# A change to a kernel

A Trainium2 kernel in raw Bass. Each change is traced through the code before it is run; then its result is given, and at the end why.

## The inputs

From the reference program:

~~~python
D_MODEL = 1024
BATCH = 1
SEQ = 512
DEPTH = 2
DEC_BATCH = 8
DEC_SEQ = 8
PAST_LEN = 2048
PAGE_SIZE = 128
HEAD_DIM = 64
A_HEADS = 8
A_KV_HEADS = 2
IDX_HEADS = 8
IDX_DIM = 64
TOPK_MAX = 256
B_HEADS = 8
C_HEADS = 8
C_KV_HEADS = 4
D_FF = 4 * D_MODEL
ROPE_THETA = 10000.0
NORM_EPS = 1e-6
SUBLN_EPS = 1e-5
Q_BLOCK = 128
A_Q_W = A_HEADS * HEAD_DIM
A_KV_W = A_KV_HEADS * HEAD_DIM
IDX_Q_W = IDX_HEADS * IDX_DIM
B_W = B_HEADS * HEAD_DIM
AB_SECTIONS = (A_Q_W, A_KV_W, A_KV_W, IDX_Q_W, IDX_DIM, IDX_HEADS, B_W, B_W, B_W)
AB_IN_W = A_Q_W + 2 * A_KV_W + IDX_Q_W + IDX_DIM + IDX_HEADS + 3 * B_W
AB_OUT_W = A_Q_W + B_W
C_Q_W = C_HEADS * 2 * HEAD_DIM
C_KV_W = C_KV_HEADS * 2 * HEAD_DIM
C_IN_W = C_Q_W + 2 * C_KV_W
kernel_name = 'hybrid_dsa_stickbreak_diffattn_step'
~~~

The reference program's inputs, by name, type and shape:

~~~text
x_prompt: float32 [1, 512, 1024]
x_sample: float32 [8, 8, 1024]
cache_a_k: float32 [1, 160, 128, 2, 64]
cache_a_v: float32 [1, 160, 128, 2, 64]
cache_a_kidx: float32 [1, 160, 128, 64]
cache_b_k: float32 [1, 160, 128, 8, 64]
cache_b_v: float32 [1, 160, 128, 8, 64]
cache_c_k: float32 [1, 160, 128, 4, 128]
cache_c_v: float32 [1, 160, 128, 4, 128]
page_table: int32 [8, 16]
norm_mix_pre: float32 [2, 1024]
norm_mix_post: float32 [2, 1024]
norm_ffn_pre: float32 [2, 1024]
norm_ffn_post: float32 [2, 1024]
w_in_ab: float32 [1, 1024, 2888]
w_out_ab: float32 [1, 1024, 1024]
w_in_c: float32 [1, 1024, 2048]
w_out_c: float32 [1, 1024, 1024]
c_lambda_q1: float32 [1, 64]
c_lambda_k1: float32 [1, 64]
c_lambda_q2: float32 [1, 64]
c_lambda_k2: float32 [1, 64]
c_subln: float32 [1, 128]
w_up: float32 [2, 1024, 4096]
w_down: float32 [2, 4096, 1024]
~~~

## The kernel

This version passes the check below. Parts that the changes do not touch are left out, as marked.

~~~python
import math
from contextlib import ExitStack
import concourse.bass as bass
import numpy as np
from concourse import mybir
F32 = mybir.dt.float32
I32 = mybir.dt.int32
ALU = mybir.AluOpType
ACT = mybir.ActivationFunctionType
AX = mybir.AxisListType
ds = bass.ds
P = 128
D = 1024
KD = D // P
SEQ = 512
NB, NQ = 8, 8
NS = NB * NQ
T = SEQ + NS
TH = T // 2
PAGES = 16
GP = 4
HD = 64
# ... lines 23 to 31 left out
IW = HALF + NS
# ... lines 33 to 35 left out
RING = 4
G_AB = 0
# ... lines 38 to 45 left out
O_AB = 0
# ... lines 47 to 63 left out
def constants():
# ... lines 65 to 76 left out
    inv = (10000.0 ** (-np.arange(32) / 32)).astype(np.float32)
    pos = np.concatenate([np.arange(SEQ), np.tile(np.arange(KEYS, KEYS + NQ), NB)]).astype(np.float32)
    ang = (pos[None, :] * inv[np.arange(P) % 32][:, None]).astype(np.float32)
    put("cos", np.cos(ang))
    put("sin", np.sin(ang))
# ... lines 82 to 85 left out
    kb, kq = np.arange(NS)[None, :] // NQ, np.arange(NS)[None, :] % NQ
    put("mask_i", np.where((rh == 1) & (kb == rb) & (kq <= rq), 0.0, -BIG))
    pe_, po = (q // 16) % 2, (q // 8) % 2
    put("mask_b", np.concatenate([np.where((kb == 2 * p + pe_) & (kq < rq), 0.0, -BIG) for p in range(NB // 2)], axis=1))
    put("mask_c", np.concatenate([np.where((kb == b) & (kq <= rq), 0.0, -BIG) for b in range(NB)], axis=1))
    put("expand", (np.arange(8)[:, None] == (np.arange(P)[None, :] // 8) % 8) * 1.0)
    put("qmask", (rq == kq) * 1.0)
# ... lines 93 to 100 left out
    put("coef", np.concatenate([comp == 0, -1.0 * (comp == 1)], axis=1) * 1.0)
# ... lines 102 to 104 left out
def trunk(nc, x_t, weights, w_v_ab, w_v_c, gains, subln, lambdas, const, pages, kidx, kv_ab, kv_c,
          y_t, ak_t, ik_t, bk_t, v_ab, ck_t, v_c):
    with ExitStack() as ctx:
# ... lines 108 to 111 left out
        n_phys = kidx.shape[0]
        cst = sb("cst", CW)
        C = {n: cst[:, COFF[n]:COFF[n] + w] for n, w in CONST}
# ... lines 115 to 117 left out
        hs = sb("hs", KD * T)[:].rearrange("p (c t) -> p c t", c=KD)
        wr0 = sb("wring", RING * D)
# ... lines 120 to 122 left out
        arena = sb("arena", 33768)
# ... lines 124 to 127 left out
        def area(start, width):
            return arena[:, start:start + width]
        U = area(0, 32 * T).rearrange("p (c t) -> p c t", c=32)
        FB0 = 32 * T
        fb = area(FB0, KD * T).rearrange("p (c t) -> p c t", c=KD)
        RNG0 = 23528
        KVR = 4
        GW = GP * 640
        kv_ring = area(RNG0, KVR * GW).rearrange("p (s x) -> p s x", s=KVR)
        norm0 = sb("norm", 4 * T)
        sqs = norm0[:, 0:2 * T].rearrange("p (s t) -> p s t", s=2)
# ... lines 139 to 146 stand in the diff
        vt0 = 18 * T
        vt = area(vt0, 5 * VW).rearrange("p (t w) -> p t w", t=5)
        per0 = vt0 + 5 * VW
# ... lines 150 to 156 stand in the diff
        trc = vc0 + 5 * 512
        wvc = area(trc, KD * 512).rearrange("p (k w) -> p k w", k=KD)
        ps = [ctx.enter_context(nc.psum_tensor(f"ps{i}", [P, 1024], F32)) for i in range(4)]
        loads, loads0 = sem("loads"), sem("loads0")
        x_landed = [sem(f"x_landed{i}") for i in range(KD // 2)]
        acc_ready, stat_done, sqx_ready = sem("acc_ready"), sem("stat_done"), sem("sqx_ready")
        sq0_ready, sq0_used = sem("sq0_ready"), sem("sq0_used")
        wv_landed = sem("wv_landed")
# ... lines 165 to 167 left out
        rot_done, rope_done = sem("rot_done"), sem("rope_done")
# ... lines 169 to 177 left out
        kv_landed = [sem(f"kv_landed{i}") for i in range(KVR)]
        kv_free = [sem(f"kv_free{i}") for i in range(KVR)]
# ... lines 180 to 185 left out
        iw_a, iw_b = sem("iw_a"), sem("iw_b")
        i_staged, i_qk, i_relu, i_add = sem("i_staged"), sem("i_qk"), sem("i_relu"), sem("i_add")
        ik_stored = sem("ik_stored")
        PH = {"I": {n: sem(f"pI_{n}") for n in ("qk", "read", "soft")}}
        for kind in ("AB", "C"):
            PH[kind] = {n: sem(f"p{kind}_{n}") for n in
                        ("qk", "read", "max", "exp", "soft", "turned", "turn_out", "pv", "out")}
        SM = {}
        for kind in ("ab", "c"):
            SM[kind] = {n: sem(f"s{kind}_{n}") for n in
                        ("staged", "qk", "out_a", "out_b", "max", "prob", "sp1", "sp2", "sp3", "prob_b", "turned",
# ... lines 197 to 203 left out
        sp_c = area(trc + 9216, 2048).rearrange("p (r x) -> p r x", r=2)
        dg_c = area(trc + 9216 + 2048, 256).rearrange("p (r x) -> p r x", r=2)
        tp_c = area(trc + 9216 + 2304, 1024).rearrange("p (r x) -> p r x", r=2)
        st_c = small[:, 32:48].rearrange("p (r x) -> p r x", r=2)
        mx_c = small[:, 48:64].rearrange("p (r x) -> p r x", r=2)
        assert trc + 9216 + 3328 + 1024 <= RNG0
        UNITS_C, STEPS_C = 32, 36
        def unit_ab(t):
            body, (r, i) = t % 16 // 8, UNITS_OF["C"][t % 8]
            c = 2 * body + r
            if t < UNITS_A:
                return AQ + c, AK, 0, c, i, t % 2, (i + 1) * P
            return BQ + c, BK + c, P + c * P, 4 + c, i, t % 2, (i + 1) * P
# ... lines 217 to 228 left out
        s_a = area(tr0, KPAD)
        z_b = area(tr0 + KPAD, KPAD)
        e_b = area(tr0 + 2 * KPAD, KPAD)
        pt_a = norm0[:, 0:KPAD]
        pt_b = area(0, KPAD)
        om = area(KPAD, 384)
        dg_a = [area(KPAD + 384, 256), area(tr0 + 3 * KPAD + 640, 256)]
        assert KPAD + 640 <= N_I * T
        qz0 = area(tr0 + 3 * KPAD, 640)
        assert tr0 + 3 * KPAD + 896 <= RNG0
        qz_a = qz0[:, 0:128].rearrange("p (e x) -> p e x", e=2)
        qz_b = qz0[:, 128:384].rearrange("p (e x) -> p e x", e=2)
        sel_e = qz0[:, 384:640].rearrange("p (h e x) -> p h e x", h=2, e=2)
        mx_a = small[:, 48:53]
        s_c = area(trc, 2 * KPAD).rearrange("p (e x) -> p e x", e=2)
        pt_c = area(trc + 2 * KPAD, 2 * KPAD).rearrange("p (e x) -> p e x", e=2)
        qz_c = area(trc + 4 * KPAD + 256, 256).rearrange("p (e x) -> p e x", e=2)
# ... lines 246 to 253 stand in the diff
        assert N_I * T + 6 * IW + 512 <= vt0
        wz = area(ti + 2 * IW + 512, 256).rearrange("p (b x) -> p b x", b=NB)
        w2 = area(ti + 2 * IW + 768, NS)
# ... lines 257 to 263 stand in the diff
        assert SEL_AT[4] <= 4 * T
        selw = area(KPAD + 640, 64)
        eq_p, cum_p, out_p = (area(512 * j, 512) for j in range(3))
        assert KPAD + 704 <= N_I * T
        cnt, sgn, kk, thr_b, keep_f, above, rest = (selw[:, 4 * j:4 * j + 4] for j in range(7))
        init_s = selw[:, 40:41]
# ... lines 270 to 272 left out
        def load_index_keys(eng, p, s, h, landed_sem):
            for g in range(PAGES // 2):
                t = p * 2 * PAGES + s * PAGES + h * 8 + g
                page = eng.value_load(ptab[0:1, t:t + 1], min_val=0, max_val=n_phys - 1)
                eng.dma_start(kx[s][64 * h:64 * h + 64, p * 1024 + g * P:p * 1024 + (g + 1) * P],
                              kidx[ds(page, 1)].rearrange("o d t -> (o d) t")).then_inc(landed_sem, 16)
        def load_slot(eng, slot, source, width, v, at, n):
# ... lines 280 to 284 left out
            eng.wait_ge(kv_free[slot], n * 4 + 4)
            eng.sem_inc(slot_free, 1)
            for pp, page in enumerate(pages_of):
                eng.dma_start(kv_ring[:, slot, pp * width:(pp + 1) * width],
                              source[v, ds(page, 1)].rearrange("o p x -> (o p) x")).then_inc(kv_landed[slot], 16)
# ... lines 290 to 309 left out
        def _(sp):
# ... lines 311 to 319 left out
            sp.dma_start(wv, w_v_ab).then_inc(wv_landed, 16)
# ... lines 321 to 327 left out
            sp.dma_start(wvc, w_v_c).then_inc(wv_landed, 16)
# ... lines 329 to 333 left out
            sp.wait_ge(ik_stored, 16)
        @block.gpsimd
        def _(pool):
            def stream(g0, g1):
                def block(g, slot):
                    pool.wait_ge(w_used, g - (RING - 1))
                    src = weights[g] if isinstance(g, int) else weights[ds(g, 1)].rearrange("o p x -> (o p) x")
                    pool.dma_start(wring[:, slot], src.rearrange("p (k m) -> p k m", k=KD)).then_inc(w_landed[slot], 16)
# ... lines 342 to 353 left out
            for j in range(AK + 1 - AQ):
                pool.wait_ge(rope_read, j + 1)
                x = qk[:, AQ + j]
                pool.tensor_tensor(x, x, C["cos"], ALU.mult)
                pool.tensor_tensor(sqs[:, j % 2], sqs[:, j % 2], C["sin"], ALU.mult)
                pool.drain()
                pool.tensor_tensor(x, x, sqs[:, j % 2], ALU.add).then_inc(rope_done, 1)
# ... lines 361 to 368 left out
        def halves(t):
            return t[:].rearrange("p (h x) -> p h x", h=2)[:, :, 0:TH]
        def two(ap):
            return ap.rearrange("p (h x) -> p h x", h=2)
        @block.tensor
        def _(pe):
# ... lines 375 to 389 left out
            def output(g, o, gstat, ostat, inp, sub, static, h0=None):
# ... lines 391 to 393 left out
                for b in range(sub):
                    slot = (gstat + b) % RING
                    pe.wait_ge(w_landed[slot], landed(g, gstat, b))
                    for k in range(KD):
                        if h0 is not None:
                            pe.wait_ge(h_ready, h0 + k + 1)
                        for h in range(2):
                            mm = pe.matmul(out[:, h * 512:h * 512 + TH], wring[:, slot, k], inp[:, b * KD + k, h * TH:(h + 1) * TH],
# ... lines 402 to 407 left out
            def dense(g0, o0, n_out, inp, sub=1, peel=0, after=None, h0=None):
                per = 4 if sub == 1 else 2
                rounds = (n_out - peel) // per
                left = n_out - peel - rounds * per
                def straight(j0, j1):
                    for j in range(j0, j1):
                        output(g0 + j * sub, o0 + j, g0 + j * sub, o0 + j, inp, sub, True, h0 if j == 0 else None)
                        if after:
                            after(j, j, True)
                straight(0, peel)
                if rounds == 0:
                    straight(peel, n_out)
                    return
                with pe.Fori(0, rounds) as i:
                    for j in range(peel, peel + per):
                        output((i, per * sub), i * per + (o0 + j), g0 + j * sub, o0 + j, inp, sub, False)
                        if after:
                            after(i * per + j, j, False)
                straight(n_out - left, n_out)
            def rotate(o0, r0, src):
                def rot(j, jstat, static):
                    if static and jstat == 0:
                        return
                    pe.wait_ge(dense_out, j + o0)
                    if not static or r0 + jstat >= 2:
                        pe.wait_ge(rope_done, j + (r0 - 1))
                    for h in range(2):
                        mm = pe.matmul(ps[2][:, h * 512:h * 512 + TH], C["rot"],
                                       src[:, jstat - 1, h * TH:(h + 1) * TH] if static
                                       else src[:, ds(j - 1, 1), h * TH:(h + 1) * TH].rearrange("p o t -> p (o t)"),
                                       start=True, stop=True)
                    mm.then_inc(rot_done, 1)
                return rot
            def token_major(v0, w, width, landed_n):
                pe.wait_ge(wv_landed, landed_n)
                for t in range(5):
                    m = P if t < 4 else NS
# ... lines 445 to 447 left out
                    for k in range(KD):
                        mm = pe.matmul(out[0:m, 0:512], hs[:, k, t * P:t * P + m], w[:, k, 0:512],
                                       start=(k == 0), stop=(k == KD - 1))
                    if width > 512:
                        for k in range(KD):
                            mm = pe.matmul(out[0:m, 512:width], hs[:, k, t * P:t * P + m], w[:, k, 512:width],
                                           start=(k == 0), stop=(k == KD - 1))
                    mm.then_inc(vtok_ready, 1)
            def i_prompt(k):
                chunk, i = UNITS_I[k]
                w = (i + 1) * P
                if k >= 2:
                    pe.wait_ge(PH["I"]["read"], k - 1)
                for s in range(2):
                    rows = slice(64 * s, 64 * s + 64)
                    pe.matmul(ps[k % 2][:, s * 512:s * 512 + w], qk[rows, IQ + chunk, i * P:(i + 1) * P],
# ... lines 464 to 469 stand in the diff
                        pe.wait_ge(kidx_landed_pool[p], 16 * PAGES)
                if b:
                    pe.wait_ge(i_relu, b)
                q = qz8[s][:, p]
                for h in range(2):
                    pe.matmul(ps[2][:, h * 512:(h + 1) * 512], q, kx[s][:, p * 1024 + h * 512:p * 1024 + (h + 1) * 512], start=True, stop=True)
                pe.matmul(ps[3][:, 0:NS], q, qk[:, IK, SEQ:T], start=True, stop=True).then_inc(i_qk, 1)
# ... lines 477 to 504 stand in the diff
                    for p in range(NB // 2):
                        mm = pe.matmul(t[32 * p:32 * p + 32, lo:lo + w], wz[:, 2 * p + s], relu8[2 * p + s][:, at:at + w],
                                       start=(s == 0), stop=(s == 1))
                        if n == 2 and s == 1:
                            mm.then_inc(i_add, 1)
            pe.wait_ge(PH["I"]["read"], len(UNITS_I))
            def rotate_a(j, jstat, static):
# ... lines 512 to 516 left out
                pe.wait_ge(dense_out, N_I + c + 1)
                if c >= 2:
                    pe.wait_ge(rope_read, c - 1)
                for h in range(2):
                    mm = pe.matmul(ps[2 + c % 2][:, h * 512:h * 512 + TH], C["rot"], qk[:, AQ + c, h * TH:(h + 1) * TH],
                                   start=True, stop=True)
                mm.then_inc(rot_done, 1)
            dense(G_AB + N_I, O_AB + N_I, N_AB - N_I, hs, peel=N_AB - N_I, after=rotate_a)
# ... lines 525 to 531 stand in the diff
            ph, sm = PH["AB"], SM["ab"]
            def q_scores(t):
                qc_, kc_, vc_, oc_, i, u, w = unit_ab(t)
                if t:
                    pe.wait_ge(ph["read"], t)
                for s in range(2):
                    rows = slice(64 * s, 64 * s + 64)
                    mm = pe.matmul(ps[0][:, s * 512:s * 512 + w], qk[rows, qc_, i * P:(i + 1) * P], qk[rows, kc_, 0:w],
                                   start=True, stop=(t < UNITS_A))
                    if t < UNITS_A:
                        mm.then_inc(ph["qk"], 1)
                if t >= UNITS_A:
                    for s in range(2):
                        pe.matmul(ps[0][:, s * 512 + i * P:s * 512 + w], C["ident"], C["strict"],
                                  start=False, stop=True).then_inc(ph["qk"], 1)
            def q_turn(t, s):
# ... lines 548 to 552 left out
                for j in range(i + 1):
# ... lines 554 to 556 left out
                    else:
                        mm = pe.transpose(ps[1][:, j * P:(j + 1) * P], tile, C["ident"])
                mm.then_inc(ph["turned"], 1)
            def q_sums(t):
# ... lines 561 to 564 left out
                for j in range(i + 1):
                    for s in range(2):
                        mm = pe.matmul(ps[1][64 * s:64 * s + 64, 512:640], vt[:, j, vc_ + 64 * s:vc_ + 64 * s + 64],
# ... lines 568 to 570 left out
            def key_group(p, g, e):
                if g == 4:
                    return qk[:, AK, SEQ:T], [qk[:, BK + c, SEQ:T] for c in range(4)]
                slot = 2 * (g % 2) + e
                pe.wait_ge(kv_landed[slot], uses_k0(p) * 64 + 64 * (g // 2 + 1))
                keys = kv_ring[:, slot].rearrange("p (n x) -> p n x", n=GP)
                return keys[:, :, 0:P], [keys[:, :, P * (c + 1):P * (c + 2)] for c in range(4)]
            def keys_a(p, g):
                w = 512 if g < 4 else NS
# ... lines 580 to 585 left out
                for e in range(2):
                    ka, kb = key_group(p, g, e)
                    for o in range(2):
                        r = 64 * e + 32 * o
                        pe.matmul(ps[2][r:r + 32, 0:w], qz_a[:, e, 32 * o:32 * o + 32], ka, start=False, stop=True).then_inc(sm["qk"], 1)
            def keys_b(p, g):
                w = 512 if g < 4 else NS
                if p * 5 + g:
                    pe.wait_ge(sm["out_b"], p * 5 + g)
                for e in range(2):
                    ka, kb = key_group(p, g, e)
                    for c in ((2, 3, 0, 1), (0, 1, 2, 3))[e]:
                        mm = pe.matmul(ps[2][32 * c:32 * c + 32, 512:512 + w], qz_b[:, e, 32 * c:32 * c + 32], kb[c],
                                       start=(e == 0), stop=(e == 1))
                        if g < 4:
                            mm.then_inc(kv_free[2 * (g % 2) + e], 1)
# ... lines 602 to 615 left out
            def values(p, g):
# ... lines 617 to 622 left out
                for e in range(2):
                    slot = 2 * (g % 2) + e
                    if g < 4:
                        pe.wait_ge(kv_landed[slot], uses_v0(p) * 64 + 64 * (g // 2 + 1))
                    for pp in range(4 if g < 4 else 1):
# ... lines 628 to 633 left out
                        for c in ((2, 3, 0, 1), (0, 1, 2, 3))[e]:
                            mm = pe.matmul(ps[3][32 * c:32 * c + 32, 576 + P * e:576 + P * (e + 1)], pt_b[:, t * P + 32 * c:t * P + 32 * c + 32],
                                           row[:, P * (c + 1):P * (c + 2)], start=False, stop=(t == 16 and e == 1))
                            if g < 4 and pp == 3:
                                mm.then_inc(kv_free[slot], 1)
# ... lines 639 to 690 left out
            pe.wait_ge(rope_done, 22)
# ... lines 692 to 695 left out
            def p_scores(n):
# ... lines 697 to 699 left out
                for s in range(2):
                    rows = slice(64 * s, 64 * s + 64)
                    pe.matmul(ps[0][:, s * 512:s * 512 + w], qc[rows, chunk, i * P:(i + 1) * P], qc[rows, 8 + body, 0:w],
                              start=True, stop=True).then_inc(cph["qk"], 1)
# ... lines 704 to 720 left out
            def c_keys(b, g):
# ... lines 722 to 728 left out
                if g < 4:
                    pe.wait_ge(kv_landed[g], uses_k(b) * 64 + 64)
                    slot = kv_ring[:, g, 0:GP * 512].rearrange("p (n x) -> p n x", n=GP)
# ... lines 732 to 734 left out
                for c in range(4):
                    pe.matmul(ps[2][32 * c:32 * c + 32, lo:lo + w], qz_c[:, b % 2, 32 * c:32 * c + 32], kc[c],
                              start=True, stop=True).then_inc(kv_free[g] if g < 4 else sm["qk"], 1)
# ... lines 738 to 745 left out
            def c_values(b, g):
# ... lines 747 to 752 left out
                for pp in range(4 if g < 4 else 1):
                    t = 4 * g + pp
                    row = kv_ring[:, g, pp * 512:(pp + 1) * 512] if g < 4 else vtc[:, 4, :]
                    for c in range(4):
                        mm = pe.matmul(ps[3][32 * c:32 * c + 32, 512:640], pt_c[:, e, t * P + 32 * c:t * P + 32 * c + 32],
                                       row[:, P * c:P * (c + 1)], start=(t == 0), stop=(t == 16))
                        if g < 4 and pp == 3:
                            mm.then_inc(kv_free[g], 1)
# ... lines 761 to 810 left out
        def _(act):
            def rstd_of(ni, tokens=False):
# ... lines 813 to 821 left out
                act.activation(rstd[:, 0:T], rstd[:, 0:T], ACT.Exp, scale=-0.5).then_inc(rstd_ready, 1)
            def first_norm():
# ... lines 824 to 830 left out
                act.activation(two(rstd[:, 0:T]), halves(ps[3]), ACT.Ln, bias=eps, scale=1.0 / D)
                act.drain()
                act.activation(rstd[:, 0:T], rstd[:, 0:T], ACT.Exp, scale=-0.5).then_inc(rstd_ready, 1)
            def gained(ni):
                for k in range(KD):
                    act.wait_ge(x_ready, KD * (ni // 2 - 1) + k + 1)
                    act.activation(hs[:, k], xs[:, k], ACT.Copy, scale=gain[:, ni * 8 + k:ni * 8 + k + 1]).then_inc(h_ready, 1)
                    act.activation(fb[:, k], xs[:, k], ACT.Square).then_inc(sqx_ready, 1)
            def mixed(g0, ni, sub=1):
                for j in range(KD):
# ... lines 841 to 844 left out
                    act.activation(two(sqs[:, j % 2]), halves(ps[j % 2]), ACT.Square).then_inc(sq_ready, 1)
                    act.activation(two(fb[:, j]), halves(ps[j % 2]), ACT.Copy).then_inc(dense_out, 1)
                rstd_of(ni)
            def outputs(g0, o0, n_out, dst, func, d0=0, after=None, scaled=0):
                def one(g, j, jreg, scale):
                    act.wait_ge(w_used, g)
                    to = dst[:, d0 + j] if jreg is None else dst[:, ds(jreg, 1)].rearrange("p o t -> p (o t)")
                    act.activation(two(to), halves(ps[(o0 + j) % 2]), func, scale=scale).then_inc(dense_out, 1)
                for j in range(2):
                    one(g0 + j + 1, j, None, SCALE if scaled else 1.0)
                if after:
                    after()
# ... lines 857 to 867 left out
            def i_prompt(k):
                w = (UNITS_I[k][1] + 1) * P
                act.wait_ge(PH["I"]["qk"], 2 * k + 2)
# ... lines 871 to 874 left out
                act.activation(z, psv, ACT.Relu, scale=SCALE).then_inc(PH["I"]["read"], 1)
            def i_sample(b):
                act.wait_ge(i_qk, b + 1)
                act.activation(relu8[b][:, 0:HALF], ps[2][:], ACT.Relu, scale=SCALE)
                act.activation(relu8[b][:, HALF:IW], ps[3][:, 0:NS], ACT.Relu, scale=SCALE).then_inc(i_relu, 1)
            act.preload_act_table_set("natural_log_exp_and_others")
            act.wait_ge(ready0, 1)
            first_norm()
            act.wait_ge(loads, 48)
            act.wait_ge(lam_sum, 1)
            act.activation(small[:, 12:14], small[:, 10:12], ACT.Exp).then_inc(lam_exp, 1)
# ... lines 886 to 902 stand in the diff
                act.activation(two(qk[:, j]), halves(ps[(O_AB + j) % 2]), ACT.Copy, scale=SCALE if query else 1.0).then_inc(dense_out, 1)
                c = j - N_I - ROT_A
                if c >= 0:
                    act.wait_ge(rot_done, N_I + c + 1)
                    if c == 0:
                        act.wait_ge(PH["I"]["soft"], len(UNITS_I))
                    if c >= 2:
                        act.wait_ge(rope_done, N_I + c - 1)
                    act.activation(two(sqs[:, c % 2]), halves(ps[2 + c % 2]), ACT.Copy).then_inc(rope_read, 1)
            for t in range(5):
                m = P if t < 4 else NS
                act.wait_ge(vtok_ready, t + 1)
                act.activation(vt[0:m, t, 0:640], ps[2 + t % 2][0:m, 0:640], ACT.Copy).then_inc(vtok_out, 1)
            act.wait_ge(rope_done, 10)
            act.drain()
            act.dma_start(ak_t, qk[:, AK, :]).then_inc(stored, 16)
            act.dma_start(bk_t, qk[:, BK:BK + 4, :]).then_inc(stored, 16)
            act.dma_start(v_ab[0:SEQ, :].rearrange("(t p) w -> p t w", p=P), vt[:, 0:4, 0:640]).then_inc(stored, 16)
            act.dma_start(v_ab[SEQ:T, :], vt[0:NS, 4, 0:640]).then_inc(stored, 16)
# ... lines 922 to 931 left out
            def q_abs(t):
                *_, i, u, w = unit_ab(t)
                act.wait_ge(ph["qk"], 2 * t + 2)
                act.activation(qk[:, AQ + 2 * u:AQ + 2 * u + 2, 0:w], both(ps[0][:], w), ACT.Abs)
            def q_log(t):
                *_, i, u, w = unit_ab(t)
                e = qk[:, AQ + 2 * u:AQ + 2 * u + 2, 0:w]
                act.drain()
                act.activation(e, e, ACT.Exp, scale=-1.0)
# ... lines 941 to 947 left out
            def q_turn_out(t, s):
# ... lines 949 to 952 left out
                act.activation(tp_ab[:, u, s * 512:s * 512 + w], ps[1][:, 0:w], ACT.Copy).then_inc(ph["turn_out"], 1)
            def turn_a_out(p, g):
# ... lines 955 to 958 left out
                act.activation(pt_a[:, g * 512:g * 512 + w], ps[3][:, 0:w], ACT.Copy).then_inc(sm["turn_a"], 1)
            def keys_b_out(p, g):
                w = 512 if g < 4 else NS
                if p:
                    act.wait_ge(sm["turned"], p * 10 - 10 + 2 * g + 2)
                if g < 4:
                    act.wait_ge(kv_free[2 * (g % 2) + 1], uses_k0(p) * 4 + 4 * (g // 2 + 2))
                else:
                    act.wait_ge(sm["new_b"], p * 4 + 4)
                act.activation(z_b[:, g * 512:g * 512 + w], ps[2][:, 512:512 + w], ACT.Copy).then_inc(sm["out_b"], 1)
# ... lines 969 to 1008 left out
            def tail(g_out, o_out, ni, g_up, o_up, g_dn, o_dn):
                mixed(g_out, ni)
                gained(ni + 1)
                if ni == 1:
                    act.wait_ge(stored, 64)
                    act.wait_ge(ik_stored, 16)
# ... lines 1015 to 1021 left out
            act.wait_ge(rope_done, 22)
            act.wait_ge(vtok_out, 10)
            act.dma_start(ck_t, qc[:, 8:12, :]).then_inc(stored, 16)
            act.dma_start(v_c[0:SEQ, :].rearrange("(t p) w -> p t w", p=P), vtc[:, 0:4, :]).then_inc(stored, 16)
            act.dma_start(v_c[SEQ:T, :], vtc[0:NS, 4, :]).then_inc(stored, 16)
# ... lines 1027 to 1036 left out
            def p_turn_out(n):
# ... lines 1038 to 1041 left out
                act.activation(tp_c[:, u, 0:w], ps[1][:, 0:w], ACT.Copy).then_inc(cph["turn_out"], 1)
            def c_keys_out(b, g):
# ... lines 1044 to 1046 left out
                if g < 4:
                    act.wait_ge(kv_free[g], uses_k(b) * 4 + 8)
                else:
                    act.wait_ge(sm["qk"], b * 4 + 4)
                act.activation(s_c[:, b % 2, g * 512:g * 512 + w], ps[2][:, lo:lo + w], ACT.Copy).then_inc(sm["out_a"], 1)
            def sub_square(c):
# ... lines 1053 to 1055 left out
                act.activation(sub_b[c // 2 % 3][:, c % 2 * 512:(c % 2 + 1) * 512], hs[:, c, 0:SEQ], ACT.Square).then_inc(sub_sq, 1)
            def sub_factor(j, stat, r):
# ... lines 1058 to 1060 left out
                act.activation(r, r, ACT.Exp, scale=-0.5).then_inc(sub_rstd, 1)
# ... lines 1062 to 1093 left out
            act.activation(sub_b[1][:, 0:512].rearrange("p (c t) -> p c t", c=KD), hs[:, :, SEQ:T], ACT.Square).then_inc(sub_sq, 1)
# ... lines 1095 to 1097 left out
        def _(dve):
            def pre_norm(ni):
                dve.wait_ge(rstd_ready, ni + 1)
                for k in range(KD):
                    dve.scalar_tensor_tensor(hs[:, k], xs[:, k], gain[:, ni * 8 + k:ni * 8 + k + 1], rstd[:, 0:T],
                                             ALU.mult, ALU.mult).then_inc(h_ready, 1)
            def squares(ni):
                for j in range(KD):
# ... lines 1106 to 1108 left out
                    elif j < KD - 1:
                        dve.tensor_tensor(acc, acc, sqs[:, j % 2], ALU.add).then_inc(sq_used, 1)
# ... lines 1111 to 1113 left out
                dve.sem_inc(sq_used, 1)
                dve.sem_inc(acc_ready, 1)
            def post_norm(ni, then=True):
                dve.wait_ge(rstd_ready, ni + 1)
                for k in range(KD + 1):
                    if k < KD:
                        dve.scalar_tensor_tensor(fb[:, k], fb[:, k], gain[:, ni * 8 + k:ni * 8 + k + 1], rstd[:, 0:T],
                                                 ALU.mult, ALU.mult)
                    if k >= 1:
                        dve.tensor_tensor(xs[:, k - 1], xs[:, k - 1], fb[:, k - 1], ALU.add).then_inc(x_ready, 1)
                    dve.drain()
                if then:
                    dve.wait_ge(sqx_ready, KD * (ni // 2 + 1))
                    dve.tensor_reduce(acc, fb.rearrange("p c t -> p t c"), AX.X, ALU.add).then_inc(acc_ready, 1)
            def rotate(n, n0, r0, dst):
                with dve.Fori(0, n) as j:
                    dve.wait_ge(rot_done, j + (r0 + 1))
                    x = dst[:, ds(j + n0, 1)].rearrange("p o t -> p (o t)")
                    dve.tensor_tensor(two(rope_t), halves(ps[2]), two(C["sin"]), ALU.mult)
                    dve.tensor_tensor(x, x, C["cos"], ALU.mult)
                    dve.drain()
                    dve.tensor_tensor(x, x, rope_t, ALU.add).then_inc(rope_done, 1)
                    dve.drain()
            def token_major(v0, dst, width):
                for t in range(5):
                    m = P if t < 4 else NS
                    dve.wait_ge(vtok_ready, v0 + t + 1)
                    dve.tensor_scalar(dst[0:m, t, 0:width], ps[2 + t % 2][0:m, 0:width], small[0:m, 24 + t:25 + t], None,
                                      ALU.mult).then_inc(vtok_out, 1)
            def square(layer, n0):
                dve.wait_ge(rstd_ready, 4 * layer + 3)
                with dve.Fori(0, N_UP) as j:
                    dve.wait_ge(dense_out, j + (n0 + 1))
                    u = U[:, ds(j, 1)].rearrange("p o t -> p (o t)")
                    dve.tensor_tensor(u, u, rstd[:, 0:T], ALU.mult)
                    dve.drain()
                    dve.tensor_tensor(u, u, u, ALU.mult).then_inc(relu_sq, 1)
            def i_prompt(k):
# ... lines 1152 to 1155 left out
                for s in range(2):
                    op = dve.scalar_tensor_tensor(acc, s_i[:, k % 2, s * 512:s * 512 + w], vt[:, i, 640 + 2 * chunk + s:641 + 2 * chunk + s],
                                                  acc, ALU.mult, ALU.add)
# ... lines 1159 to 1165 left out
            dve.sem_inc(ready0, 1)
# ... lines 1167 to 1170 left out
            dve.tensor_tensor(lv[:, 0], lv[:, 0], lv[:, 1], ALU.mult)
            dve.tensor_tensor(lv[:, 2], lv[:, 2], lv[:, 3], ALU.mult)
            dve.drain()
            dve.tensor_reduce(small[:, 10:11], lv[:, 0], AX.X, ALU.add)
            dve.tensor_reduce(small[:, 11:12], lv[:, 2], AX.X, ALU.add)
            dve.drain()
            dve.sem_inc(lam_sum, 1)
            dve.wait_ge(lam_exp, 1)
            dve.tensor_tensor(lam, small[:, 12:13], small[:, 13:14], ALU.subtract)
            dve.tensor_scalar(small[:, 9:10], small[:, 8:9], 1.0 - LAMBDA_INIT, None, ALU.mult)
            dve.drain()
            dve.tensor_scalar(lam, lam, LAMBDA_INIT, None, ALU.add)
# ... lines 1183 to 1189 stand in the diff
                dve.memset(qz8[s], 0.0)
            dve.memset(wz, 0.0)
# ... lines 1192 to 1210 stand in the diff
                i_prompt(k)
            dve.wait_ge(i_add, NB // 2)
            dve.tensor_copy(pen_s[:, 0:HALF], ps[2][:])
            dve.tensor_tensor(pen_s[:, HALF:IW], ps[3][:, 0:NS], C["mask_i"], ALU.add)
            dve.drain()
            dve.sem_inc(pen_ready, 1)
            scores = [pen_s] + [pen_p[:, OFF[i]:OFF[i] + (i + 1) * P] for i in range(1, 4)]
            swap = [i ^ 8 for i in range(32)]
            def count(src, scalar, op, out=junk, tiles=4):
                for j in range(tiles):
                    x = scalar if isinstance(scalar, float) else scalar[:, j:j + 1]
                    dve.tensor_scalar(out[j], src[j], x, None, op, ALU.add, accum_out=cnt[:, j:j + 1])
# ... lines 1223 to 1225 left out
            def search_round():
                count(flip, cand_i.bitcast(F32), ALU.is_ge)
                dve.tensor_scalar(keep_f[:, 0:1], cnt[:, 0:1], other, kk[:, 0:1], ALU.add, ALU.is_ge)
# ... lines 1229 to 1235 left out
            dve.wait_ge(ik_stored, 16)
# ... lines 1237 to 1239 left out
            dve.tensor_tensor(cnt[:, 0:1], cnt[:, 0:1], other, ALU.add)
# ... lines 1241 to 1247 left out
            dve.tensor_scalar(sgn, keep_f, 2.0, -1.0, ALU.mult, ALU.add)
            dve.tensor_tensor(kk, kk, keep_f, ALU.mult)
            dve.drain()
            dve.tensor_tensor(kk, kk, C["topk_neg"], ALU.add)
            for j in range(4):
                dve.tensor_scalar(flip[j], scores[j], sgn[:, j:j + 1], None, ALU.mult)
# ... lines 1254 to 1258 left out
            dve.tensor_tensor(thr_b, thr_i.bitcast(F32), sgn, ALU.mult)
            dve.drain()
            count(scores, thr_b, ALU.is_gt, tiles=1)
            dve.tensor_tensor(cnt[:, 0:1], cnt[:, 0:1], other, ALU.add)
# ... lines 1263 to 1266 left out
            dve.scalar_tensor_tensor(init_s, other, -1.0, C["coef"][:, 1:2], ALU.mult, ALU.mult)
            dve.drain()
            dve.tensor_tensor_scan(cum[0], flip[0], flip[0], init_s, ALU.add, ALU.bypass)
            dve.drain()
            dve.scalar_tensor_tensor(flip[0], cum[0], rest[:, 0:1], flip[0], ALU.is_le, ALU.mult)
            dve.drain()
            dve.scalar_tensor_tensor(flip[0], scores[0], thr_b[:, 0:1], flip[0], ALU.is_gt, ALU.add)
# ... lines 1274 to 1278 left out
            dve.wait_ge(rope_done, 10)
# ... lines 1280 to 1297 left out
            def q_max(t):
                *_, i, u, w = unit_ab(t)
                dve.wait_ge(ph["qk"], 2 * t + 2)
# ... lines 1301 to 1303 left out
                dve.tensor_tensor(z, both(ps[0][:], w), pen_p[:, OFF[i]:OFF[i] + w].unsqueeze(1).broadcast_to([P, 2, w]),
                                  ALU.add).then_inc(ph["read"], 1)
# ... lines 1306 to 1313 left out
                    op = dve.tensor_scalar(dg_a[u][:, s * P:(s + 1) * P], C["ident"], st_p[:, u, 4 + s:5 + s], None, ALU.mult)
# ... lines 1315 to 1327 left out
            def q_out(t):
                qc_, kc_, vc_, oc_, i, u, w = unit_ab(t)
                dve.wait_ge(ph["pv"], 2 * t + 2)
                dve.tensor_copy(hs[:, oc_, i * P:(i + 1) * P], ps[1][:, 512:640]).then_inc(ph["out"], 1)
            def stage(p):
                for e in range(2):
                    tok = slice(p * 16 + e * NQ + SEQ, p * 16 + e * NQ + SEQ + NQ)
                    for o in range(2):
                        rows = slice(64 * o, 64 * o + 64)
# ... lines 1337 to 1344 left out
                dve.sem_inc(sm["staged"], 1)
            def keys_a_out(p, g):
# ... lines 1347 to 1349 left out
                dve.wait_ge(sm["qk"], p * 20 + 4 * g + 4)
# ... lines 1351 to 1353 left out
            def masked(p):
# ... lines 1355 to 1357 left out
                dve.sem_inc(sm["sp1"], 1)
# ... lines 1359 to 1377 left out
            def weigh(p):
# ... lines 1379 to 1386 left out
                dve.sem_inc(sm["weighed"], 1)
            def pair_out(p):
# ... lines 1389 to 1393 left out
                dve.tensor_copy(hs[:, 4:8, tok:tok + 16], ps[3][:, 576:640].rearrange("p (c q) -> p c q", c=4)).then_inc(sm["done"], 1)
# ... lines 1395 to 1453 left out
            def p_max(n):
                body, chunk, i, u, w = unit_c(n)
                both = ps[0][:].rearrange("p (s x) -> p s x", s=2)
                dve.wait_ge(cph["qk"], 2 * n + 2)
# ... lines 1458 to 1461 left out
            def p_mix(n):
# ... lines 1463 to 1467 left out
                dve.tensor_scalar(dg_c[:, u], C["ident"], st_c[:, u, 4:5], None, ALU.mult)
                dve.drain()
                z0, z1 = (sp_c[:, u, s * 512:s * 512 + w] for s in range(2))
                dve.scalar_tensor_tensor(z0, z1, st_c[:, u, 6:7], z0, ALU.mult, ALU.add).then_inc(cph["soft"], 1)
            def p_out(n):
                body, chunk, i, u, w = unit_c(n)
                dve.wait_ge(cph["pv"], n + 1)
                dve.tensor_copy(hs[:, chunk, i * P:(i + 1) * P], ps[1][:, 512:640]).then_inc(cph["out"], 1)
            def c_stage(b):
                tok = slice(b * NQ + SEQ, b * NQ + SEQ + NQ)
                for o in range(2):
                    rows = slice(64 * o, 64 * o + 64)
# ... lines 1480 to 1482 left out
                dve.sem_inc(sm["staged"], 1)
# ... lines 1484 to 1504 left out
            def c_weigh(b):
                e = b % 2
                dve.wait_ge(sm["pv"], b * 4 + 4)
                dve.tensor_scalar(om_c[:, e], ps[3][:, 512:640], small[:, 20 + e:21 + e], None, ALU.mult).then_inc(sm["weighed"], 1)
            def c_out(b):
                dve.wait_ge(sm["picked"], b + 1)
                dve.tensor_copy(hs[:, 0:8, b * NQ + SEQ:b * NQ + SEQ + NQ],
                                ps[3][:, 512:576].rearrange("p (c q) -> p c q", c=8)).then_inc(sm["done"], 1)
                dve.drain()
            def sub_scale(j):
                dve.wait_ge(sub_rstd, j + 1)
                z = hs[:, 2 * j:2 * j + 2, 0:SEQ]
                dve.scalar_tensor_tensor(z, z, small[:, 9:10], sub_b[j % 3].rearrange("p (c t) -> p c t", c=2),
                                         ALU.mult, ALU.mult).then_inc(sub_done, 1)
# ... lines 1519 to 1555 left out
            z = hs[:, :, SEQ:T]
            dve.scalar_tensor_tensor(z, z, small[:, 9:10], sub_b[1][:, 0:512].rearrange("p (c t) -> p c t", c=KD),
                                     ALU.mult, ALU.mult).then_inc(sub_done, 1)
            tail(1, 5, O_UP1)
def kernel(x_prompt, x_sample, cache_a_k, cache_a_v, cache_a_kidx, cache_b_k, cache_b_v, cache_c_k, cache_c_v,
           page_table, norm_mix_pre, norm_mix_post, norm_ffn_pre, norm_ffn_post, w_in_ab, w_out_ab, w_in_c, w_out_c,
           c_lambda_q1, c_lambda_k1, c_lambda_q2, c_lambda_k2, c_subln, w_up, w_down):
    import concourse.bacc as bacc
    from concourse.bass_utils import run_bass_kernel_spmd
    def flat(a, *shape):
        return np.asarray(a).reshape(shape)
# ... lines 1567 to 1573 stand in the diff
    up, down = np.asarray(w_up), np.asarray(w_down)
    def blocks(w):
        k, n = w.shape
        return w.reshape(k // D, KD, P, n // P, P).transpose(3, 0, 2, 1, 4).reshape(-1, P, D)
    weights = np.concatenate([blocks(w) for w in (cols_ab, out_ab, up[0], down[0], w_c[:, :1536], flat(w_out_c, D, D), up[1], down[1])])
    def by_row(w):
        return np.ascontiguousarray(w.reshape(KD, P, -1).transpose(1, 0, 2))
    x = np.concatenate([flat(x_prompt, SEQ, D), flat(x_sample, NS, D)])
    ak, av, ki = np.asarray(cache_a_k)[0], np.asarray(cache_a_v)[0], np.asarray(cache_a_kidx)[0]
    bk, bv, ck, cv = (np.asarray(c)[0] for c in (cache_b_k, cache_b_v, cache_c_k, cache_c_v))
    n = ak.shape[0]
    gains = np.stack([np.asarray(g)[layer] for layer in range(2) for g in (norm_mix_pre, norm_mix_post, norm_ffn_pre, norm_ffn_post)])
    keys_ab = np.concatenate([ak.reshape(n, P, 1, P), bk.reshape(n, P, 4, P)], axis=2).transpose(0, 3, 2, 1).reshape(n, P, 640)
    values_ab = np.concatenate([av.reshape(n, P, P), bv.reshape(n, P, 512)], axis=2)
# ... lines 1588 to 1594 stand in the diff
        "lambdas": np.concatenate([flat(v, HD) for v in (c_lambda_q1, c_lambda_k1, c_lambda_q2, c_lambda_k2)]),
        "const": constants(),
        "pages": flat(page_table, 1, NB * PAGES),
        "kidx": ki.transpose(0, 2, 1),
        "kv_ab": np.stack([keys_ab, values_ab]),
        "kv_c": np.stack([ck.reshape(n, P, 4, P).transpose(0, 3, 2, 1).reshape(n, P, 512), cv.reshape(n, P, 512)]),
    }
    outs = {"y_t": (P, KD, T), "ak_t": (P, T), "ik_t": (64, T), "bk_t": (P, 4, T), "v_ab": (T, 640),
# ... lines 1603 to 1605 left out
    ins = [nc.dram_tensor(k, v.shape, mybir.dt.from_np(v.dtype), kind="ExternalInput").ap() for k, v in arrays.items()]
# ... lines 1607 to 1613 left out
    rows = [(ak_n.T, (2, HD)), (v_n[:, :P], (2, HD)), (ik_n.T, (HD,)), (tokens(bk_n), (8, HD)), (v_n[:, P:], (8, HD)),
            (tokens(ck_n), (4, 2 * HD)), (vc_n, (4, 2 * HD))]
    prompt = [np.ascontiguousarray(a[:SEQ]).reshape(1, 1, SEQ, *s) for a, s in rows]
    sample = [np.ascontiguousarray(a[SEQ:]).reshape(1, NB, NQ, *s) for a, s in rows]
    return (np.ascontiguousarray(y[:SEQ]).reshape(1, SEQ, D), np.ascontiguousarray(y[SEQ:]).reshape(NB, NQ, D),
            *prompt, *sample)
~~~

## The check

Each version is built for the chip and then run in the instruction-level simulator with its race detector on. The run must end, and the outputs must be finite and agree with the reference within bounds. A version can fail by a data race, a semaphore race, a deadlock, NaN or inf, wrong values, a read of memory that it has not written, or a refusal by the build. The simulator fills memory that was never written with NaN and refuses most reads of bytes that still belong to an earlier tile.

## Change 1, to the kernel above

~~~diff
--- before.py
+++ after.py
@@ -139,8 +139,8 @@
         rstd = norm0[:, 2 * T:3 * T]
         acc = norm0[:, 3 * T:4 * T]
         rope_t = sqs[:, 0]
-        IQ, IK, AQ, AK, BQ, BK = 0, 4, 5, 9, 10, 14
-        N_I = IK + 1
+        IK, IQ, AQ, AK, BQ, BK = 0, 1, 5, 9, 10, 14
+        N_I = IQ + 4
         USES0 = 2 * NB
         VW = 648
         qk = area(0, 18 * T).rearrange("p (c t) -> p c t", c=18)
@@ -150,7 +150,7 @@
         pen_s = area(per0, IW)
         pen_p = area(per0 + IW, PW)
         tr0 = per0 + IW + PW
-        wv = area(RNG0, KD * VW).rearrange("p (k w) -> p k w", k=KD)
+        wv = area(RNG0 + 2 * GW, KD * 640).rearrange("p (k w) -> p k w", k=KD)
         qc = area(0, 12 * T).rearrange("p (c t) -> p c t", c=12)
         vc0 = 12 * T
         vtc = area(vc0, 5 * 512).rearrange("p (t w) -> p t w", t=5)
@@ -246,8 +246,8 @@
         sub_b = [norm0[:, 0:1024], norm0[:, 1024:2048], area(trc + 9216 + 3328, 1024)]
         om_c = area(trc + 4 * KPAD, 256).rearrange("p (e x) -> p e x", e=2)
         assert trc + 4 * KPAD + 512 <= RNG0
-        kx = [area(tr0, 4096), area(RNG0 + KD * VW, 4096)]
-        assert RNG0 + KD * VW + 4096 <= arena.shape[-1]
+        kx = [area(tr0, 4096), area(RNG0, 4096)]
+        assert 2 * GW >= 4096 and 2 * GW + KD * 640 <= KVR * GW
         ti = tr0 + 4096
         relu8 = [area(N_I * T + b * IW if b < 6 else ti + (b - 6) * IW, IW) for b in range(NB)]
         qz8 = [area(at, 512).rearrange("k (p x) -> k p x", p=4) for at in (N_I * T + 6 * IW, ti + 2 * IW)]
@@ -257,7 +257,7 @@
         iw_t = sqs[0:8, 1]
         assert ti + 768 + 2 * IW + NS <= RNG0
         UNITS_I = [(2 * it + r, i) for it in range(2) for r in range(2) for i in range(1, 4)]
-        ORDER_I = "S0 P0 P1 S1 P2 S2 P3 P4 S3 P5 S4 P6 P7 S5 P8 S6 P9 P10 S7 P11".split()
+        ORDER_I = "P0 P1 P2 S0 P3 S1 P4 S2 P5 S3 P6 S4 P7 S5 P8 S6 P9 P10 S7 P11".split()
         SEL_W = [IW] + [(i + 1) * P for i in range(1, 4)]
         SEL_AT = [sum(SEL_W[:j]) for j in range(5)]
         flip, junk, cum = ([area(at + SEL_AT[j], SEL_W[j]) for j in range(4)] for at in (0, tr0, tr0 + SEL_AT[4]))
@@ -464,6 +464,8 @@
                               qk[rows, IK, 0:w], start=True, stop=True).then_inc(PH["I"]["qk"], 1)
             def i_sample(b):
                 p, s = b // 2, b % 2
+                if b == 0:
+                    pe.wait_ge(i_staged, 1)
                 if s == 0:
                     pe.wait_ge(kidx_landed[p], 16 * (PAGES if p < 2 else 2 * PAGES))
                     if p < 2:
@@ -477,28 +479,26 @@
             pe.wait_ge(loads0, 32)
             first_stats()
             pe.wait_ge(loads, 48)
-            dense(G_AB, O_AB, N_I, hs, peel=N_I, after=rotate(O_AB, 0, qk), h0=0)
-            rotate(O_AB, 0, qk)(N_I, N_I, True)
-            pe.wait_ge(wv_landed, 16)
-            for k in range(KD):
-                for h in range(2):
-                    mm = pe.matmul(ps[3][0:8, h * 512:h * 512 + TH], wv[:, k, 640:648], hs[:, k, h * TH:(h + 1) * TH],
-                                   start=(k == 0), stop=(k == KD - 1))
-            mm.then_inc(iw_a, 1)
+            rotate_i = rotate(O_AB, 0, qk)
+            def after_i(j, jstat, static):
+                rotate_i(j, jstat, static)
+                if j == 2:
+                    pe.wait_ge(iw_b, 1)
+                    for t in range(4):
+                        pe.transpose(ps[3][:, t * 8:(t + 1) * 8], iw_t[:, t * P:(t + 1) * P], C["ident"][0:8, 0:8])
+                    pe.matmul(ps[3][:, 512:512 + NS], C["expand"][0:8, :], iw_t[:, SEQ:T], start=True, stop=True).then_inc(iw_a, 1)
+            dense(G_AB, O_AB, N_I, hs, peel=N_I, after=after_i, h0=0)
+            rotate_i(N_I, N_I, True)
             pe.wait_ge(dense_out, N_I)
-            pe.wait_ge(iw_b, 1)
-            for t in range(4):
-                pe.transpose(ps[0][:, t * 8:(t + 1) * 8], iw_t[:, t * P:(t + 1) * P], C["ident"][0:8, 0:8])
-            pe.matmul(ps[0][:, 512:512 + NS], C["expand"][0:8, :], iw_t[:, SEQ:T], start=True, stop=True).then_inc(iw_a, 1)
-            pe.wait_ge(iw_b, 2)
             pe.wait_ge(rope_done, N_I)
-            pe.wait_ge(i_staged, 1)
             for what in ORDER_I:
                 if what[0] == "P":
                     i_prompt(int(what[1:]))
                 else:
                     i_sample(int(what[1:]))
             pe.wait_ge(i_relu, NB)
+            for slot in range(2):
+                pe.sem_inc(kv_free[slot], 4)
             parts = [(ps[2], 0, 0, 512), (ps[2], 512, 512, 512), (ps[3], 0, HALF, NS)]
             for n, (t, lo, at, w) in enumerate(parts):
                 for s in range(2):
@@ -525,7 +525,7 @@
             pe.wait_ge(rope_read, 5)
             token_major(0, wv, 640, 16)
             pe.wait_ge(vtok_out, 5)
-            for slot in range(KVR):
+            for slot in range(2, KVR):
                 pe.sem_inc(kv_free[slot], 4)
             pe.wait_ge(dense_out, N_AB)
             pe.wait_ge(rope_done, 10)
@@ -886,17 +886,18 @@
             for j in range(N_I):
                 act.wait_ge(w_used, G_AB + j + 1)
                 act.activation(two(qk[:, j]), halves(ps[j % 2]), ACT.Copy).then_inc(dense_out, 1)
+                if j == IK:
+                    act.activation(two(iw_t), halves(ps[j % 2])[64:72], ACT.Copy, scale=8 ** -0.5).then_inc(iw_b, 1)
                 if j < 4:
                     load_index_keys(act, 2 + j // 2, 1, j % 2, kidx_landed[2 + j // 2])
-            act.wait_ge(iw_a, 1)
-            act.activation(two(iw_t), halves(ps[3])[0:8], ACT.Copy, scale=8 ** -0.5).then_inc(iw_b, 1)
+                if j == 3:
+                    act.wait_ge(rope_done, 1)
+                    act.dma_start(ik_t, qk[0:64, IK, :]).then_inc(ik_stored, 16)
             for what in ORDER_I:
                 if what[0] == "P":
                     i_prompt(int(what[1:]))
                 else:
                     i_sample(int(what[1:]))
-            act.wait_ge(rope_done, N_I)
-            act.dma_start(ik_t, qk[0:64, IK, :]).then_inc(ik_stored, 16)
             for j in range(N_I, N_AB):
                 act.wait_ge(w_used, G_AB + j + 1)
                 query = AQ <= j < AK or BQ <= j < BK
@@ -1183,7 +1184,6 @@
             dve.drain()
             dve.tensor_scalar(small[:, 3:4], lam, -1.0, None, ALU.mult)
             dve.scalar_tensor_tensor(wrow[:, 0:1], C["coef"][:, 1:2], lam, C["coef"][:, 0:1], ALU.mult, ALU.add)
-            rotate(N_I, 0, 0, qk)
             dve.memset(vt[64:128, 4, :], 0.0)
             dve.memset(pen_p, 0.0)
             for s in range(2):
@@ -1192,19 +1192,34 @@
             dve.drain()
             for i in range(4):
                 dve.tensor_copy(pen_p[:, OFF[i] + i * P:OFF[i] + (i + 1) * P], C["tri"])
-            dve.wait_ge(iw_a, 2)
-            dve.tensor_copy(vt[:, 0:4, 640:648], ps[0][:, 0:32].rearrange("p (t h) -> p t h", t=4))
-            dve.tensor_tensor(w2, ps[0][:, 512:512 + NS], C["qmask"], ALU.mult).then_inc(iw_b, 1)
-            dve.drain()
+            for j in range(N_I):
+                dve.wait_ge(rot_done, j + 1)
+                dve.tensor_tensor(two(rope_t), halves(ps[2]), two(C["sin"]), ALU.mult)
+                dve.tensor_tensor(qk[:, j], qk[:, j], C["cos"], ALU.mult)
+                dve.drain()
+                if j == IK:
+                    dve.tensor_tensor(qk[:, j], qk[:, j], rope_t, ALU.add)
+                    dve.drain()
+                    dve.tensor_copy(qk[64:128, j], qk[0:64, j]).then_inc(rope_done, 1)
+                else:
+                    dve.tensor_tensor(qk[:, j], qk[:, j], rope_t, ALU.add).then_inc(rope_done, 1)
+                dve.drain()
+                if j == 2:
+                    dve.wait_ge(iw_a, 1)
+                    dve.tensor_copy(vt[:, 0:4, 640:648], ps[3][:, 0:32].rearrange("p (t h) -> p t h", t=4))
+                    dve.tensor_tensor(w2, ps[3][:, 512:512 + NS], C["qmask"], ALU.mult)
+                    dve.drain()
+                    for s in range(2):
+                        for half in range(2):
+                            rows = slice(64 * half, 64 * half + 64)
+                            dve.tensor_copy(wz[rows].rearrange("k (p s) x -> k p s x", s=2)[:, :, s, 16 * s + 8 * half:16 * s + 8 * half + 8],
+                                            w2[rows].rearrange("k (p s q) -> k p s q", s=2, q=NQ)[:, :, s, :])
             for s in range(2):
                 for half in range(2):
                     to = qz8[s][64 * half:64 * half + 64, :, 64 * half:64 * half + 64].rearrange("k p (c o q) -> k p c o q", c=4, o=2)
                     for o in range(2):
                         dve.tensor_copy(to[:, :, :, o, :],
                                         qk[64 * o:64 * o + 64, IQ:IQ + 4, SEQ:T].rearrange("k c (p s q) -> k p c s q", s=2, q=NQ)[:, :, :, s, :])
-                    rows = slice(64 * half, 64 * half + 64)
-                    dve.tensor_copy(wz[rows].rearrange("k (p s) x -> k p s x", s=2)[:, :, s, 16 * s + 8 * half:16 * s + 8 * half + 8],
-                                    w2[rows].rearrange("k (p s q) -> k p s q", s=2, q=NQ)[:, :, s, :])
             dve.drain()
             dve.sem_inc(i_staged, 1)
             for k in range(len(UNITS_I)):
@@ -1567,7 +1582,7 @@
     order = np.concatenate([np.concatenate([np.arange(64) + 64 * h, np.arange(64) + 64 * (h + 4)]) for h in range(4)])
     w_ab = flat(w_in_ab, D, -1)
     a_q, a_k, a_v, i_q, i_k, i_w, b_q, b_k, b_v = np.split(w_ab, np.cumsum([512, 128, 128, 512, 64, 8, 512, 512]), axis=1)
-    cols_ab = np.concatenate([i_q, i_k, i_k, a_q[:, order], a_k, b_q, b_k], axis=1)
+    cols_ab = np.concatenate([i_k, i_w, np.zeros((D, 56), np.float32), i_q, a_q[:, order], a_k, b_q, b_k], axis=1)
     w_c = flat(w_in_c, D, -1)
     out_ab = flat(w_out_ab, D, D)
     out_ab = np.concatenate([out_ab[:512][order], out_ab[512:]])
@@ -1588,7 +1603,7 @@
     arrays = {
         "x_t": x.T.reshape(KD, P, T).transpose(1, 0, 2),
         "weights": weights,
-        "w_v_ab": by_row(np.concatenate([a_v, b_v, i_w], axis=1)),
+        "w_v_ab": by_row(np.concatenate([a_v, b_v], axis=1)),
         "w_v_c": by_row(w_c[:, 1536:]),
         "gains": gains.reshape(8, KD, P).transpose(2, 0, 1).reshape(P, 64),
         "subln": flat(c_subln, P, 1),
~~~

### Trace

1. Hunks in order.
- Columns: IK moves 4→0, IQ 0→1; N_I = IQ + 4 = 5, as before.
- `wv` moves to RNG0 + 2*GW, width KD*640.
- `kx[1]` moves to RNG0.
- ORDER_I puts P0 P1 P2 first.
- PE `i_sample(0)` waits `i_staged`.
- PE: the 16 weight matmuls into ps[3][0:8] go. Transposes and expand move into `after_i` at j == 2, into ps[3], with one `iw_a`. `kv_free[0..1]` get +4 after `i_relu` NB.
- PE later: only slots 2, 3 are freed after token_major.
- ACT: at j == IK a second read of ps[0], partitions 64:72, into `iw_t`, incrementing `iw_b`. The ik_t store moves to j == 3.
- DVE: `rotate` becomes a static loop with a copy of rows 0:64 to 64:128 for IK; vt, w2 and wz are filled at j == 2.
- Host: block 0 becomes i_k, i_w, 56 zero columns; w_v_ab loses i_w.

2. Widths and space. Block 0 is 64 + 8 + 56 = 128 columns, and i_w lands on output rows 64..71, which `[64:72]` selects. i_q fills blocks 1..4, then a_q 5..8, a_k 9, b_q 10..13, b_k 14..17, matching the constants. GW = 2560, so `kx[1]` covers 23528..27624, and `wv` covers 28648..33768, exactly the arena end. `wv` lies over ring slots 2 and 3 and `kx[1]` over slots 0 and 1. They are disjoint.

3. Are slots 0 and 1 released too early? PE waits `i_relu` 8 before `sem_inc`. ACT increments it after `i_qk`, which follows every matmul reading `kx`. The key reads are finished. Slots 2 and 3 are freed after `vtok_out` 5, beyond the last `wv` read. Each slot still gets one increment of 4. Closed.

4. Rotation by hand. PE after_i(0): `rotate` returns at once. after_i(1): waits dense_out 1, rotates qk[:,0] into ps[2], rot_done 1. after_i(2): waits dense_out 2 and rope_done 1, rot_done 2, then iw_b 1, transposes, iw_a 1. The final call with 5 waits rope_done 4 and gives rot_done 5. DVE j = 0 waits rot_done 1, adds, drains, copies rows 0:64 to 64:128, rope_done 1. DVE j = 2 waits rot_done 3, which PE issues in after_i(3) without needing anything from DVE past rope_done 2. Then iw_a 1 is already issued. No cycle here.

5. ACT at j == 3 waits rope_done 1. That needs DVE past `lam_exp`, which ACT incremented before the loop, and rot_done 1, which needs dense_out 1. No cycle. The store reads qk[0:64, 0]; the add has drained before the copy that increments rope_done. Later DVE writes touch only other columns. Closed.

6. `i_w` in rows 64..71 of qk[:,0] is rotated as rubbish, then overwritten by the row copy before rope_done 1. The PE read of qk[:,0] is complete at rot_done 1. The single-input copy between partitions 0 and 64 shares no two-input hazard. Finite values result.

7. ps[3] reuse. `first_norm` reads halves(ps[3]) on ACT before the loop; PE writes ps[3] only after iw_b 1, incremented by ACT later than that read and than its drain. DVE reads ps[3] after iw_a 1; the next PE write there is `i_sample(0)`, behind `i_staged`. The transposes and the expand matmul use different banks (columns 0..31 and 512..575). Closed.

8. The `iw_t` and rope scratch. `iw_t` is sqs row 1, `rope_t` row 0, so they are disjoint. The definition of `s_i` is left out; if it lies over sqs, ACT's first prompt write follows PH qk, which follows rope_done 5 and the transposes in PE order, and PE matmuls complete in order. Closed on the printed waits.

9. P0 P1 P2 before S0: ACT may wait at P2 for DVE to use P0. DVE reaches P0 after `i_staged`, which needs only rope_done 5 work. PE's wait in `i_sample(0)` is for the same increment. No cycle. The wz rows are written after w2 is drained and after the memsets, and the last drain precedes `i_staged`.

10. The new second read of ps[0]. ACT at j = 0 issues `act.activation(two(qk[:, j]), halves(ps[j % 2]), ACT.Copy).then_inc(dense_out, 1)` and only then `act.activation(two(iw_t), halves(ps[j % 2])[64:72], ...).then_inc(iw_b, 1)`. Does dense_out 1 still mean that ps[0] is free? It fires on completion of the first activation; the second has yet to read both banks of ps[0]. PE output(2) writes the same ps[0] with start=True matmuls.

11. What holds output(2)? Between output(1) and output(2) stands after_i(1), which waits dense_out 1 and no more; its rope wait needs jstat >= 2. `w_landed[2]` comes from the pool, whose first four blocks need no `w_used`. `h_ready` is waited only for j == 0. The bank-release wait in `output` is among lines 391 to 393, left out. With two alternating buffers, its natural value for o = 2 is dense_out 1. The `mixed` code agrees: it reads ps[j % 2] twice and puts dense_out on the second, last read. The wait on iw_b stands in after_i(2), which runs after output(2) has been issued.

12. Could a stronger hidden wait close it? A wait for dense_out 2 before output(2) would order the pair, since ACT is strict FIFO and the j = 1 copy follows the `iw_t` read. That would make output(2) wait for its predecessor's evacuation and defeat the two buffers, so it is unlikely. By duration the `iw_t` read probably ends during output(1)'s 16 matmuls, but no semaphore says so. The Trainium skill's PSUM page makes a TensorE write beside a ScalarE read of one bank and quadrant a collision. Rows 64..71 lie in a quadrant that output(2) writes.

13. Weighing. Layout, ring release, rotation counts and staging close. The remaining fault is the ps[0] read issued after dense_out 1, unordered with output(2)'s write. A detector that follows semaphore order should report it early, before any value is compared. The forecast is a data race, with the reservation that the bank wait itself is among the omitted lines.

Verdict before the run: it fails with a data race (chance of passing: 29 in 100).

### Result

The version failed with a data race.

~~~text
PsumBankConflict: PSUM bank conflict (core 0): PE WRITE(ps0) and the earlier Activation READ(ps0) both use PSUM bank 0, partitions 64-95, and nothing orders them: the earlier instruction is Activation instruction #13 and engine PE is only synchronized with Activation instructions through #12.
Prior Instruction I-10647 : ACT Activation out=[dt.float32@norm_set+576:[[2304, 8], [1, 576]]] in=[dt.float32@ps0_set+65536:[[1024, 8], [512, 2], [1, 288]], 0, 0.3535533905932738, 0] func=ActivationFunctionType.Copy  update:S[iw_b]++1
Current Instruction I-5365 :  PE Matmult wait:S[w_landed2]>=16 out=[dt.float32@ps0_set:[[1024, 128], [1, 288]]] in=[dt.float32@hs_set:[[4608, 128], [1, 288]], dt.float32@wring_set+2048:[[4096, 128], [1, 128]]] start_tensor_calc=True stop_tensor_calc=False tile_size=(128, 128) tile_position=(0, 0) 
~~~

## Trying a fix

Steps 10 and 11 found it. Activation instruction #13, I-10647, is the `iw_t` read of `ps0` at partitions 64-71. PE is synchronized only through #12, the `qk` copy that carries `dense_out`. I-5365, gated by `w_landed2`, is the matmul of output(2).

~~~diff
--- before.py
+++ after.py
@@ -886,7 +886,7 @@
             for j in range(N_I):
                 act.wait_ge(w_used, G_AB + j + 1)
-                act.activation(two(qk[:, j]), halves(ps[j % 2]), ACT.Copy).then_inc(dense_out, 1)
                 if j == IK:
                     act.activation(two(iw_t), halves(ps[j % 2])[64:72], ACT.Copy, scale=8 ** -0.5).then_inc(iw_b, 1)
+                act.activation(two(qk[:, j]), halves(ps[j % 2]), ACT.Copy).then_inc(dense_out, 1)
                 if j < 4:
                     load_index_keys(act, 2 + j // 2, 1, j % 2, kidx_landed[2 + j // 2])
~~~

With the `iw_t` read first, `dense_out` 1 comes from the last read of `ps[0]`, so the synchronization that PE already has covers both, as in `mixed`. All counts and areas stay the same, and both reads follow the same `w_used` wait. The risk is a later fault hidden by this early stop, in the moved staging, `ps[3]`, or the early release of ring slots 0 and 1, whose printed waits appear sufficient. Chance of passing: 84 in 100.

The patched version passed the check.

The pass confirms that the synchronization PE already had covers both reads of `ps[0]` once `dense_out` is on the later one. It cures the fault with no added wait and keeps every part of the change. The other hunks passed together with it; no run tested one alone, and the patched version was not run on a chip.

## Why change 1 failed

The deciding rule is that two engines on one PSUM bank and quadrant must be ordered; it is in the Trainium skill's PSUM page and in the message. Before the change each block's `ps[j % 2]` had one read in this loop, which carried `dense_out`, and the index weights were read from `ps[3]`.

On a chip an overlap would raise `PSUM_COLLISION` and spoil data, and a late read would take the next block's sums. The order is missing there too; whether the timing meets it is not run.

The trace in hindsight. The forecast was right, by the real cause. Step 10 decided it, and step 11 placed the `iw_b` wait after output(2). Steps 11 and 12 rested on the left-out lines 391 to 393 for the bank wait and inferred dense_out 1; the message bears this out. Step 8 rested on the left-out definition of `s_i`. The sentence in step 5 that later DVE writes touch only other columns is false: `flip` starts at arena offset 0 and so lies over `qk[:, IK]`. The store is kept from the printed writes to `flip` by `dve.wait_ge(ik_stored, 16)`, which stands before them, so the step's conclusion does not suffer. The patched version, which differs from the failing one only in the order of the two activations, settles the doubts about ring release, rotation, `ps[3]` reuse and the new unit order for the check. The estimate in step 12 that the read probably ends during output(1) stays not run.

To carry over. When a change adds a second read of a double-buffered PSUM tensor, check that the increment releasing the buffer is on the last read in the engine's order, or that another wait covering the new read stands before the next write of that bank.
